# A change to a kernel

A Trainium2 kernel in Tile for eight cores. Each change is traced through the code before it is run; then its result is given, and at the end why.

## The inputs

From the reference program:

~~~python
D_MODEL = 1024
BATCH = 1
SEQ = 1024
DEPTH = 2
GRID_W = 64
ATTN_Q_HEADS = 8
ATTN_KV_HEADS = 2
ATTN_HEAD_DIM = 64
ATTN_WIDTH = ATTN_Q_HEADS * ATTN_HEAD_DIM
ATTN_KV_WIDTH = ATTN_KV_HEADS * ATTN_HEAD_DIM
Q_BLOCK = 128
RET_HEADS = 4
RET_HEAD_DIM = 128
RET_WIDTH = RET_HEADS * RET_HEAD_DIM
RET_CHUNK = 128
N_BRANCHES = 2
ROPE_THETA = 10000.0
EPS = 1e-6
IN_SPLITS = (ATTN_WIDTH, ATTN_KV_WIDTH, ATTN_KV_WIDTH, ATTN_WIDTH,
             RET_WIDTH, RET_WIDTH, RET_WIDTH, RET_WIDTH, N_BRANCHES * D_MODEL)
D_IN = sum(IN_SPLITS)
kernel_name = "hybrid_gqa_retention_gated_encoder"
_drawn_inputs = setup_float32
def setup_float32(seed: int = 0) -> dict:
    key = jax.random.key(0)
    ks = jax.random.split(key, 14)
    f32 = jnp.float32
    x = jax.random.normal(ks[0], (BATCH, SEQ, D_MODEL), f32)
    norm_g = 1.0 + 0.02 * jax.random.normal(ks[1], (DEPTH, D_MODEL), f32)
    w_in = jax.random.normal(ks[2], (DEPTH, D_MODEL, D_IN), f32) * D_MODEL ** -0.5
    attn_q_norm = 1.0 + 0.02 * jax.random.normal(ks[3], (DEPTH, ATTN_HEAD_DIM), f32)
    attn_k_norm = 1.0 + 0.02 * jax.random.normal(ks[4], (DEPTH, ATTN_HEAD_DIM), f32)
    base_logit = jnp.log(2.0 ** (5.0 + jnp.arange(RET_HEADS, dtype=f32)) - 1.0)
    ret_decay_fwd = base_logit[None] + 0.1 * jax.random.normal(ks[5], (DEPTH, RET_HEADS), f32)
    ret_decay_bwd = base_logit[None] + 0.1 * jax.random.normal(ks[6], (DEPTH, RET_HEADS), f32)
    ret_gn_w = 1.0 + 0.02 * jax.random.normal(ks[7], (DEPTH, RET_WIDTH), f32)
    w_branch_attn = jax.random.normal(ks[8], (DEPTH, ATTN_WIDTH, D_MODEL), f32) * ATTN_WIDTH ** -0.5
    w_branch_ret = jax.random.normal(ks[9], (DEPTH, RET_WIDTH, D_MODEL), f32) * RET_WIDTH ** -0.5
    w_out = jax.random.normal(ks[10], (DEPTH, D_MODEL, D_MODEL), f32) * D_MODEL ** -0.5
    final_norm_g = 1.0 + 0.02 * jax.random.normal(ks[11], (D_MODEL,), f32)
    return {"x": x, "norm_g": norm_g, "w_in": w_in, "attn_q_norm": attn_q_norm,
            "attn_k_norm": attn_k_norm, "ret_decay_fwd": ret_decay_fwd,
            "ret_decay_bwd": ret_decay_bwd, "ret_gn_w": ret_gn_w,
            "w_branch_attn": w_branch_attn, "w_branch_ret": w_branch_ret,
            "w_out": w_out, "final_norm_g": final_norm_g}
def setup_float32(seed=0):
    import zlib
    import numpy as np
    out = dict(_drawn_inputs(seed))
    spreads = {}
    factors = {'norm_g': 2.789,
     'attn_q_norm': 8.0,
     'attn_k_norm': 8.0,
     'ret_gn_w': 6.353,
     'final_norm_g': 2.831}
    for name, (base, spread) in spreads.items():
        noise = np.random.default_rng([zlib.crc32(name.encode()), seed]).standard_normal(out[name].shape)
        drawn = base * np.exp(spread * noise) if base else spread * noise
        out[name] = __import__('jax').numpy.asarray(drawn.astype(out[name].dtype))
    for name, factor in factors.items():
        out[name] = (out[name] * factor).astype(out[name].dtype)
    return out
def setup_inputs():
    return {k: jnp.asarray(v).astype(jnp.bfloat16) for k, v in setup_float32(0).items()}
~~~

## The kernel

This version passes the check below. Parts that the changes do not touch are left out, as marked.

~~~python
import numpy as np
from concourse import mybir, bass
from concourse.masks import make_identity
from concourse.libnrt import PhysicalAddress, get_dma_mask_from_physical, logical_to_physical_core_id
F32 = mybir.dt.float32
F16 = mybir.dt.float16
BF16 = mybir.dt.bfloat16
ALU = mybir.AluOpType
ACT = mybir.ActivationFunctionType
AX = mybir.AxisListType
P = 128
NR = 8
EPS = 1e-6
GROUP = [list(range(NR))]
QA, KA, VA, GA, QR, KR, VR, GR, GM = 0, 512, 640, 768, 1280, 1792, 2304, 2816, 3328
OFF_K, OFF_V, OFF_KR, OFF_VR, PAY = 0, 256, 388, 900, 1412
def input_shard_spec():
    return {"x": (None, ("core_a", "core_b"), None)}
def rope_tables():
    s = np.arange(1024)
    row, col = (s // 64).astype(np.float64), (s % 64).astype(np.float64)
    parts = []
    for hd in (64, 128):
        da = hd // 2
        inv = 10000.0 ** (-np.arange(0, da, 2) / da)
        ang = np.stack([row[:, None] * inv, col[:, None] * inv], axis=1)
        c, sn = np.cos(ang), np.sin(ang)
        parts.append(np.stack([c, c], axis=2).reshape(1024, hd))
        parts.append(np.stack([-sn, sn], axis=2).reshape(1024, hd))
    return np.concatenate(parts, axis=1).astype(np.float16)
# ... lines 31 to 45 left out
def kernel(tc, ins, outs):
    nc = tc.nc
    V, S, G, T = nc.vector, nc.scalar, nc.gpsimd, nc.tensor
# ... lines 49 to 54 left out
    def after(d, ins_):
        tc.add_manual_dep(d.ins, ins_.ins.name,
                          mybir.DependencyInfo(mybir.DependencyClass.Sync, mybir.DependencyReason.DATA),
                          reason="load after exchange")
    def ld(out, in_, depth=2):
        d = nc.sync.dma_start(out=out, in_=in_)
        if len(dma_log) >= depth:
            tc.add_manual_dep(d.ins, dma_log[-depth].ins.name,
                              mybir.DependencyInfo(mybir.DependencyClass.Sync, mybir.DependencyReason.DATA),
                              reason="bounded loads in flight")
        dma_log.append(d)
        return d
# ... lines 67 to 77 left out
    ):
        def t1k(shape, name):
            return tp.tile(shape, F16, name=name, tag="t1k", bufs=14)
        def t2k(shape, dt, name):
            return tp.tile(shape, dt, name=name, tag="t2k", bufs=3)
        rope = cp.tile([P, 2, 384], F16, name="rope")
        rk = cp.tile([P, 16], F32, name="rk")
        gn_rows = cp.tile([16, P], BF16, name="gn_rows")
        qkw = cp.tile([P, 2, 2, 64], BF16, name="qkw")
        dec = cp.tile([P, 2, 8], BF16, name="dec")
        gnw = cp.tile([P, 2, 512], BF16, name="gnw")
        fng = cp.tile([P, 1024], BF16, name="fng")
        xb = [sp.tile([P, 1024], BF16, name=f"xb{m}", tag=("tgL", "tgs")[m]) for m in range(2)]
# ... lines 91 to 98 left out
        def wload(src, los, n, tag="w", depth=2, cut=1):
            t = wp.tile([P, 8, 2 * n], BF16, name="wt", tag=tag, bufs=2 if tag == "wkv" else 8)
            v = src.rearrange("(k p) c -> p k c", p=P)
            for k in range(0, 8, 8 // cut):
                for r, lo in enumerate(los):
                    ks = slice(k, k + 8 // cut)
                    ld(t[:, ks, r * n:(r + 1) * n], v[:, ks, bass.ds(lo + par * n, n)], depth)
            return t
        def load_layer(l):
# ... lines 108 to 118 left out
            for b in range(2):
                d[f"gm{b}"] = wp.tile([P, 8, 512], BF16, name="wt", tag="w")
# ... lines 121 to 124 left out
        def load_gm(l, d, b, i):
            v = w_in[l].rearrange("(k p) c -> p k c", p=P)[:, i * 4:i * 4 + 4, bass.ds(GM + b * 1024 + par * 512, 512)]
            return ld(d[f"gm{b}"][:, i * 4:i * 4 + 4, :], v)
        def load_late(l, d, gate):
# ... lines 129 to 134 left out
            for nm, src in (("wba", w_ba[l]), ("wbr", w_br[l])):
                t = wp.tile([P, 2, 4, 512], BF16, name="wt", tag="w")
# ... lines 137 to 143 left out
            for j, c in ((0, par * 512), (1, (1 - par) * 512)):
                t = wp.tile([P, 4, 1024], BF16, name="wt", tag="w")
# ... lines 146 to 149 left out
        ident32 = cp.tile([P, P], F32, name="ident32")
        ident = cp.tile([P, P], F16, name="ident")
        identb = cp.tile([16, 16], BF16, name="identb")
        mhalf = cp.tile([P, 8], F32, name="mhalf")
        kscale = cp.tile([P, 1], F32, name="kscale")
        wz = cp.tile([P, 512], F16, name="wz")
        V.memset(wz[:], 0.0)
        ones = cp.tile([P, P], F16, name="ones")
# ... lines 158 to 160 left out
        iot = sp.tile([P, 5, P], F32, name="iot", tag="AT", bufs=2)
# ... lines 162 to 164 left out
        pay = [cp.tile([P, PAY], F16, name=f"pay{l}") for l in range(2)]
        every = cp.tile([P, NR, OFF_KR], F16, name="every")
        evp = cp.tile([P, 2, PAY - OFF_KR], F16, name="evp")
        evs = cp.tile([P, 2, 3, 256], F16, name="evs")
        qw = cp.tile([P, 4, 3, P], F16, name="qw")
        lgs = cp.tile([P, 8], F32, name="lgs")
        lgt = cp.tile([P, 4, 2], F32, name="lgt")
        kexp = cp.tile([P, 2, 4, 2], F32, name="kexp")
        kd = cp.tile([P, 2, 2, 2, 2], F16, name="kd")
        qT = cp.tile([P, 8, P], F16, name="qT")
        qrT = cp.tile([P, 4, P], F16, name="qrT")
        ug = cp.tile([P, 2, 512], F16, name="ug")
        tgR = cp.tile([P, 2, 512], F16, name="tgR")
        hTr = cp.tile([P, 1026], F16, name="hTr")
        rsc = cp.tile([P, 2, 3], F32, name="rsc")
        nmz = cp.tile([P, 8, 65], F16, name="nmz")
# ... lines 181 to 186 left out
        def keep_warm(n, pool=None):
            ps = po_.tile([P, 512], F32, name="pso") if pool is None else pool.tile([P, 512], F32, name="psf")
            for _ in range(n):
                T.matmul(ps[:], lhsT=wz[:, 0:P], rhs=wz[:], start=True, stop=True)
        junk1 = cp.tile([P, 1], F32, name="junk1")
        lg = cp.tile([P, 16], F32, name="lg")
        l1 = cp.tile([P, 16], F32, name="l1")
        nlg = cp.tile([P, 16], F32, name="nlg")
        gT = cp.tile([P, 16], F32, name="gT")
        dpos = cp.tile([P, 5, P], F16, name="dpos")
        dneg = cp.tile([P, 5, P], F16, name="dneg")
        dm = cp.tile([P, 4, 5, P], F16, name="dm")
        atab = cp.tile([P, 2, 2, 2, 2, 64], F16, name="atab")
        x = cp.tile([P, 1024], F32, name="x")
        x16 = cp.tile([P, 1024], F16, name="x16")
        ssx = cp.tile([P, 2, 4], F32, name="ssx")
        def make_atab(l, t):
            sc = 0.125 if t == 0 else 1.0
            w_ = qkw[:, t, l, :]
            wv = w_.rearrange("p (a f j) -> p a f j", a=2, f=2)
            for m in range(2):
                V.scalar_tensor_tensor(atab[:, l, t, m, 0, :], rope[:, m, 0:64], sc, w_, ALU.mult, ALU.mult)
                sv = rope[:, m, 64:128].rearrange("p (a f j) -> p a f j", a=2, f=2)
                ov = atab[:, l, t, m, 1, :].rearrange("p (a f j) -> p a f j", a=2, f=2)
                for f in range(2):
                    V.scalar_tensor_tensor(ov[:, :, f, :], sv[:, :, f, :], sc, wv[:, :, 1 - f, :], ALU.mult, ALU.mult)
        def rstd_x(l):
            r = tp.tile([P, 8], F32, name="rs", bufs=4)
            G.tensor_tensor(r[:, 0:1], ssx[:, l, 2:3], mhalf[:, 0:1], ALU.pow)
            return r
        def rel_pos(dst, c, op):
            V.tensor_scalar(dst[:, 0:2], iot[:, 0:2], rk[:, c:c + 1], 0.0, ALU.add, op)
            for d in range(2, 5):
                V.tensor_scalar(dst[:, d], iot[:, d], rk[:, c + d:c + d + 1], 0.0, ALU.add, op)
        class Masks:
            def __init__(self, l):
                self.l, self.ne, self.nm, self.t = l, 0, 0, []
            def exp(self, n=1):
                for _ in range(n):
                    h, b = divmod(self.ne, 2)
                    i = self.l * 4 + h
                    e = tp.tile([P, 5, P], F16, name="eb" if b else "ef", bufs=2)
                    if b:
                        S.activation(e[:], dneg[:], ACT.Exp, scale=nlg[:, 8 + i:9 + i])
                    else:
                        S.activation(e[:], dpos[:], ACT.Exp, scale=lg[:, i:i + 1])
                    self.t.append(e)
                    self.ne += 1
            def combine(self, n=2, eng=None):
                for _ in range(n):
                    h, m = divmod(self.nm, 2)
                    if m:
                        ef, eb = self.t[2 * h:2 * h + 2]
                        (eng or G).tensor_tensor(dm[:, h], ef[:], eb[:], ALU.mult)
                    self.nm += 1
        masks = [Masks(l) for l in range(2)]
        def rstd_ms(ss, n, inv):
            ms = tp.tile([P, 8], F32, name="ms", bufs=4)
            r = tp.tile([P, 8], F32, name="rs", bufs=4)
            V.tensor_scalar(ms[:, 0:n], ss, inv, EPS, ALU.mult, ALU.add)
            with tc.high_priority():
                G.tensor_tensor(r[:, 0:n], ms[:, 0:n], mhalf[:, 0:n], ALU.pow)
            return r
        def rope_rot(dst, t, tabc, tabs, nh, hd):
            a = t1k([P, 512], "ra")
            b = t1k([P, 512], "rb")
            n = nh * hd
            q = hd // 4
            av = a[:, 0:n].rearrange("p (h d) -> p h d", h=nh)
            tv = t.rearrange("p (h d) -> p h d", h=nh)
            V.tensor_tensor(av, tv, tabc.unsqueeze(1).to_broadcast([P, nh, hd]), ALU.mult)
            t5 = t.rearrange("p (h a f j) -> p h a f j", h=nh, a=2, f=2)
            b5 = b[:, 0:n].rearrange("p (h a f j) -> p h a f j", h=nh, a=2, f=2)
            s4 = tabs.rearrange("p (a f j) -> p a f j", a=2, f=2)
            for f in range(2):
                V.tensor_tensor(
                    b5[:, :, :, f, :], t5[:, :, :, 1 - f, :],
                    s4[:, :, f, :].unsqueeze(1).to_broadcast([P, nh, 2, q]), ALU.mult)
            return lambda: V.tensor_tensor(dst, a[:, 0:n], b[:, 0:n], ALU.add)
        def sumsq(src, ss_col, eng, first=0.0):
            junk = t2k([P, 1024], F16, "junk")
            n = src.shape[-1]
            if eng == "act":
                S.activation(junk[:, 0:n], src, ACT.Square, scale=1.0 / 32, accum_out=ss_col)
            else:
                V.tensor_tensor_reduce(junk[:, 0:n], src, src, 1.0 / 1024, first, ALU.mult, ALU.add, ss_col)
        def x_T(pt, src, ks=range(8)):
            for k in ks:
                T.matmul(pt[:, k, :], lhsT=src[:, k * P:(k + 1) * P], rhs=ident[:], start=True, stop=True)
        def x_out(pt, l, dst, cuts):
            dv = dst[:, 0:1024].rearrange("p (k q) -> p k q", k=8)
            for a, b in cuts:
                o = V.tensor_tensor(dv[:, a:b], pt[:, a:b],
                                    gT[:, l * 8 + a:l * 8 + b].unsqueeze(2).to_broadcast([P, b - a, P]), ALU.mult)
            return o
        def rs_half(m, r):
            V.tensor_copy(out=rsc[:, m, 0:1], in_=r)
            V.tensor_scalar(rsc[:, m, 1:2], r, 0.5, None, ALU.mult)
            V.tensor_scalar(rsc[:, m, 2:3], r, P ** -0.5, None, ALU.mult)
        def each_arm():
            for arm in tc.SwitchCoreId([mybir.EngineType.Pool], n=256):
                lg_ = arm.logical
                r = lg_ % 8
                pd = logical_to_physical_core_id(lg_ - r + (r ^ 1), arm.node_id_4, trn_type="TRN2")
                yield r % 2, arm.pa, PhysicalAddress.from_phys(pd)
        def fused_pair(cc, sem, moves):
            for p_, me, peer in each_arm():
                ts = []
                for k, (dst, src0, src1) in enumerate(moves):
                    n = 8 // len(moves)
                    m0 = ((1 << n) - 1) << (k * n)
                    ts.append(bass.RemoteDMATransfer(
                        dma_engine_mask=m0, src=src0, dst=bass.Dst(dst(p_), rid=me.rid, pnc=me.pnc, write_sem=sem.sem)))
                    ts.append(bass.RemoteDMATransfer(
                        dma_engine_mask=m0 << 8, src=src1, dst=bass.Dst(dst(p_), rid=peer.rid, pnc=peer.pnc, write_sem=sem.sem)))
                cc.remote_dma_fused(ts)
        def to_peer(cc, sem, dst, src):
            for p_, me, peer in each_arm():
                cc.remote_dma(dst, src, remote_sem=sem, pid=peer.pnc, routing_id=peer.rid, dma_engine_mask=0xffff)
        dflat = dec[:].rearrange("p a b -> p (a b)")
        V.tensor_scalar(l1[:], dflat, -1.0, None, ALU.mult)
        V.tensor_tensor(l1[:], l1[:], dflat, ALU.min)
        S.activation(l1[:], l1[:], ACT.Exp)
        S.activation(l1[:], l1[:], ACT.Ln, bias=1.0)
        S.activation(junk1[:], kscale[:], ACT.Exp)
        V.tensor_copy(out=ident[:], in_=ident32[:])
        V.tensor_copy(out=identb[:], in_=ident32[0:16, 0:16])
        gps = pb.tile([P, 16], BF16, name="psb")
        keep_warm(9)
        T.transpose(gps[:], gn_rows[:], identb[:])
        for l in range(2):
            w = wl
            shared = [every[:], evp[:], evs[:], qT[:], qrT[:], ug[:], tgR[:], hTr[:]]
            mk = masks[l]
            with tc.collective(replica_groups=GROUP, shared_outs=shared, sems=8) as cc:
                hTp = hTr
                if l == 0:
                    hTo = sp.tile([P, 1026], F16, name="hTo")
                    hTp = sp.tile([P, 1026], F16, name="hTp", tag="goT")
                    ss0 = tp.tile([P, 8], F32, name="ss", bufs=4)
                    ss1 = tp.tile([P, 8], F32, name="ss", bufs=4)
                    pts = [pa.tile([P, 8, P], F32, name="psa") for m in range(2)]
                    for m in range(2):
                        x_T(pts[m], xb[m])
                    keep_warm(4)
                    V.tensor_copy(out=gT[:], in_=gps[:])
                    x_out(pts[0], 0, hTo, ((0, 2), (2, 5), (5, 8)))
                    sumsq(xb[0][:], ss0[:, 0:1], "act")
                    sumsq(xb[1][:], ss1[:, 0:1], "act")
                    x_out(pts[1], 0, hTp, ((0, 2), (2, 5), (5, 8)))
                    V.tensor_scalar(lg[:], dflat, 0.0, None, ALU.min)
                    V.tensor_tensor(lg[:], lg[:], l1[:], ALU.subtract)
                    V.tensor_scalar(nlg[:], lg[:], -1.0, None, ALU.mult)
                    r0 = rstd_ms(ss0[:, 0:1], 1, 1.0)
                    rel_pos(dpos, 0, ALU.max)
                    rs_half(0, r0[:, 0:1])
                    r1 = rstd_ms(ss1[:, 0:1], 1, 1.0)
                    rel_pos(dneg, 5, ALU.min)
                    rs_half(1, r1[:, 0:1])
                    mk.exp(1)
                    G.tensor_copy(out=x[:], in_=xb[0][:])
                hTs = (hTo, hTp)
                def zmm(nm, m, c0, n, ps, ks=range(8)):
                    for k in ks:
                        T.matmul(ps, lhsT=hTs[m][:, k * P:(k + 1) * P], rhs=w[nm][:, k, c0:c0 + n], start=(k == 0), stop=(k == 7))
                if l == 1:
                    keep_warm(1)
                    kps = po_.tile([P, 512], F32, name="pso")
                    q0 = pb.tile([P, 1, 512], F32, name="psb")
                    zmm("kv", 0, 0, 128, kps[:, 0:128], range(0, 4))
                    zmm("q", 0, 0, 512, q0[:, 0], range(0, 2))
                    x_T(pt, x16, range(6, 8))
                    r = rstd_x(0)
                    h_done = x_out(pt, l, hTo, ((6, 8),))
                    zmm("q", 0, 0, 512, q0[:, 0], range(2, 6))
                    zmm("kv", 0, 0, 128, kps[:, 0:128], range(4, 8))
                    zmm("q", 0, 0, 512, q0[:, 0], range(6, 8))
                    V.tensor_copy(out=hTo[:, 1024:1025], in_=r[:, 0:1])
                    V.tensor_tensor(hTo[:, 1025:1026], r[:, 0:1], hTo[:, 1024:1025], ALU.subtract)
                    rs_half(0, r[:, 0:1])
                    to_peer(cc, cc.sems[4], hTr[:], hTo[:])
                    cc.wait_inc(cc.sems[4], 16, acquire=[hTr[:]])
                    for a, n in ((768, 256), (0, 512), (512, 256)):
                        V.scalar_tensor_tensor(x[:, a:a + n], po[a][:, 0:n], 0.5, x[:, a:a + n], ALU.mult, ALU.add)
                    for i in range(2):
                        after(load_gm(1, w, 1, i), h_done)
                def gmm(b, m, ps, us=range(8)):
                    for u in us:
                        cb = u // 2
                        for k in range(u % 2 * 4, u % 2 * 4 + 4):
                            T.matmul(ps[:, cb * P:(cb + 1) * P], lhsT=w[f"gm{b}"][:, k, cb * P:(cb + 1) * P],
                                     rhs=hTn[:, m, k * P:(k + 1) * P], start=(k == 0), stop=(k == 7))
                hTn = sp.tile([P, 2, 1024], F16, name="hTn")
                rb = sp.tile([P, 2, P], F16, name="rb")
                dg = [None] * 2
                def r_diag(m):
                    dg[m] = tp.tile([P, P], F16, name="dg")
                    V.tensor_scalar(dg[m][:], ident[:], rsc[:, m, 0:1], None, ALU.mult)
                def r_rows():
                    pt = pb.tile([P, 2, P], F32, name="psb")
                    for m in range(2):
                        T.matmul(pt[:, m, :], lhsT=ones[:], rhs=dg[m][:], start=True, stop=True)
                    S.copy(rb[:], pt[:])
                def h_norm(m):
                    V.tensor_tensor(hTn[:, m].rearrange("p (k q) -> p k q", k=8),
                                    hTs[m][:, 0:1024].rearrange("p (k q) -> p k q", k=8),
                                    rb[:, m].unsqueeze(1).to_broadcast([P, 8, P]), ALU.mult)
                py = pay[l]
                if l == 1:
                    G.memset(qT[64:65], 0.0)
                qs = sp.tile([P, 2, 4, P], F16, name="qs")
                ugs = sp.tile([P, 2, 512], F16, name="ugs", tag="mT")
                qro, qrr, kr_ = [None] * 2, [None] * 2, [None] * 2
                def sq_red(z, nh):
                    n = nh * 64
                    sq = t2k([P, 512], F32, "sq")
                    S.activation(sq[:, 0:n].rearrange("p (h d) -> p h d", h=nh), z, ACT.Square)
                    ss = tp.tile([P, 8], F32, name="ss", bufs=4)
                    return sq, ss
                def red_ms(sq, ss, nh):
                    V.tensor_reduce(ss[:, 0:nh], sq[:, 0:nh * 64].rearrange("p (h d) -> p h d", h=nh), AX.X, ALU.add)
                    return rstd_ms(ss[:, 0:nh], nh, 1.0 / 64)
                def q_copy(m, ps):
                    zq = t1k([P, 512], "zk")
                    S.activation(zq[:], ps[:, 0], ACT.Copy, scale=rsc[:, m, 0:1])
                    return zq
                def q_rope(m, zq):
                    qn = t1k([P, 256], "qn")
                    qrr[m] = t1k([P, 256], "krr")
                    adds = [rope_rot(qn[:], zq[:, 0:256], atab[:, l, 0, m, 0, :], atab[:, l, 0, m, 1, :], 4, 64),
                            rope_rot(qrr[m][:], zq[:, 256:512], rope[:, m, 128:256], rope[:, m, 256:384], 2, P)]
                    for add in adds:
                        add()
                    return qn
                def q_scale(m, qn, rs):
                    qro[m] = t1k([P, 256], "qro")
                    V.tensor_tensor(
                        qro[m][:].rearrange("p (h d) -> p h d", h=4), qn[:].rearrange("p (h d) -> p h d", h=4),
                        rs[:, 0:4].unsqueeze(2).to_broadcast([P, 4, 64]), ALU.mult)
                def q_T(m):
                    pt = pb.tile([P, 4, P], F16, name="psb")
                    for h in range(2):
                        T.transpose(pt[:, 2 + h, :], qro[m][:, h * P:(h + 1) * P], ident[:])
                    for h in range(2):
                        T.transpose(pt[:, h, :], qrr[m][:, h * P:(h + 1) * P], ident[:])
                    return S.copy(qs[:, m], pt[:])
                def kr_copy(m, ps):
                    zr = t1k([P, 256], "zr")
                    S.activation(zr[:], ps[:, 0, 0:256], ACT.Copy, scale=rsc[:, m, 2:3])
                    S.activation(py[:, OFF_VR + m * 256:OFF_VR + (m + 1) * 256], ps[:, 0, 256:512], ACT.Copy,
                                 scale=rsc[:, m, 0:1])
                    kr_[m] = t1k([P, 256], "krr")
                    return zr
                def kr_rope(m, zr):
                    return rope_rot(kr_[m][:], zr[:], rope[:, m, 128:256], rope[:, m, 256:384], 2, P)
                def kr_T():
                    pt = pb.tile([P, 2, 2, P], F16, name="psb")
                    for m in range(2):
                        for h in range(2):
                            T.transpose(pt[:, m, h, :], kr_[m][:, h * P:(h + 1) * P], ident[:])
                    return S.copy(py[:, OFF_KR:OFF_KR + 512].rearrange("p (m g q) -> p m g q", m=2, g=2), pt[:])
                kdec = [None] * 2
                def k_dec(m):
                    kdec[m] = t1k([P, 2, 2, P], "kdec")
                    V.tensor_tensor(kdec[m][:], kr_[m][:].rearrange("p (h d) -> p h d", h=2).unsqueeze(1).to_broadcast([P, 2, 2, P]),
                                    kd[:, :, l, :, m].unsqueeze(3).to_broadcast([P, 2, 2, P]), ALU.mult)
                def state():
                    ps = pb.tile([P, 2, 2, P], F32, name="psb")
                    for a in range(2):
                        for hh in range(2):
                            for m in range(2):
                                o = OFF_VR + m * 256 + hh * P
                                T.matmul(ps[:, a, hh, :], lhsT=kdec[m][:, a, hh, :], rhs=py[:, o:o + P],
                                         start=(m == 0), stop=(m == 1))
                    st = sp.tile([P, 2, 256], F16, name="st")
                    S.copy(st[:].rearrange("p a (h e) -> p a h e", h=2), ps[:])
                    for arm in tc.SwitchCoreId([mybir.EngineType.Pool], n=256):
                        lg_ = arm.logical
                        r = lg_ % 8
                        c = r // 2
                        ts, load = [], [0] * 16
                        me = logical_to_physical_core_id(lg_, arm.node_id_4, trn_type="TRN2")
                        for k in range(8):
                            ck = k // 2
                            if ck == c:
                                continue
                            ph = logical_to_physical_core_id(lg_ - r + k, arm.node_id_4, trn_type="TRN2")
                            to = PhysicalAddress.from_phys(ph)
                            can = get_dma_mask_from_physical(me, ph)
                            two = sorted((e for e in range(16) if can >> e & 1), key=lambda e: load[e])[:2]
                            for e in two:
                                load[e] += 1
                            ts.append(bass.RemoteDMATransfer(
                                dma_engine_mask=sum(1 << e for e in two), src=st[:, 0 if c < ck else 1, :],
                                dst=bass.Dst(evs[:, r % 2, (c - ck) % 4 - 1, :], rid=to.rid, pnc=to.pnc,
                                             write_sem=cc.sems[7].sem)))
                        cc.remote_dma_fused(ts)
                    cc.wait_inc(cc.sems[7], 12, acquire=[evs[:]])
                def gg_act(m, ps):
                    th = t2k([P, 512], F32, "th")
                    S.activation(th[:], ps[:], ACT.Tanh, scale=rsc[:, m, 1:2])
                    return th
                def gg_mul(m, ps, th):
                    V.scalar_tensor_tensor(ugs[:, m], th[:], 1.0, ps[:], ALU.add, ALU.mult)
                def qslot():
                    return pa.tile([P, 2, 512], F32, name="psa")
                if l == 0:
                    kps = po_.tile([P, 512], F32, name="pso")
                zk = t1k([P, 2, 128], "zk")
                def k_sq():
                    for m in range(2):
                        S.activation(zk[:, m], kps[:, m * P:(m + 1) * P], ACT.Copy, scale=rsc[:, m, 0:1])
                    r_ = sq_red(zk[:, :, 0:64], 2)
                    G.tensor_copy(out=py[:, OFF_V:OFF_V + 132].rearrange("p (m c) -> p m c", m=2)[:, :, 0:64], in_=zk[:, :, 64:128])
                    return r_
                def k_rope():
                    kn = t1k([P, 2, 64], "kn")
                    adds = [rope_rot(kn[:, m], zk[:, m, 0:64], atab[:, l, 1, m, 0, :], atab[:, l, 1, m, 1, :], 1, 64)
                            for m in range(2)]
                    for add in adds:
                        add()
                    return kn
                def k_out():
                    kro = t1k([P, 2, 64], "kro")
                    V.tensor_tensor(kro[:], kn[:], rsk[:, 0:2].unsqueeze(2).to_broadcast([P, 2, 64]), ALU.mult)
                    return kro
                def k_send():
                    pt = pb.tile([P, 4, P], F16, name="psb")
                    T.transpose(pt[:, 0, :], kro[:].rearrange("p m d -> p (m d)"), ident[:])
                    for m in range(2):
                        S.copy(py[0:64, OFF_K + m * P:OFF_K + (m + 1) * P], pt[m * 64:(m + 1) * 64, 0, :])
                    with tc.high_priority():
                        return cc.remote_dma_broadcast_einops(every[:], py[:, 0:OFF_KR], remote_sem=cc.sems[0],
                                                              repeat="R p f -> S p R f")
                def q_sq(zq):
                    return sq_red(zq[:, 0:256].rearrange("p (h d) -> p h d", h=4), 4)
                if l == 0:
                    q0, q1 = qslot(), qslot()
# ... lines 525 to 533 left out
                    r_diag(1)
                    make_atab(0, 1)
                    rq0 = red_ms(*sq0, 4)
                    make_atab(0, 0)
                    sk = k_sq()
                    sq1 = q_sq(zq1)
                    r_rows()
                    mk.exp(1)
                    r0_ = qslot()
                    zmm("kr", 0, 0, 512, r0_[:, 0])
                    zr0 = kr_copy(0, r0_)
                    rsk = red_ms(*sk, 2)
                    lv = lg[:].rearrange("p (al s hh) -> p al s hh", s=2, hh=2)
                    G.tensor_scalar(lgt[:], lv[:, :, 0, :], rk[:, 11:12], None, ALU.mult)
                    G.tensor_scalar(lgs[:].rearrange("p (al hh) -> p al hh", hh=2), lv[:, :, 1, :], rk[:, 10:11], None, ALU.mult)
                    G.tensor_tensor(lgs[:], lgs[:], lgt[:].rearrange("p al hh -> p (al hh)"), ALU.add)
                    for a in range(2):
                        G.tensor_tensor(kexp[:, a], lgs[:, a * 4:a * 4 + 4].unsqueeze(2).to_broadcast([P, 4, 2]),
                                        rk[:, 12 + 2 * a:14 + 2 * a].unsqueeze(1).to_broadcast([P, 4, 2]), ALU.mult)
                    kn = k_rope()
                    rq1 = red_ms(*sq1, 4)
                    kro = k_out()
                    qn0 = q_rope(0, zq0)
# ... lines 557 to 559 left out
                else:
# ... lines 561 to 567 left out
                    r_diag(0)
                    V.tensor_tensor(rsc[:, 1, 0:1], hTr[:, 1024:1025], hTr[:, 1025:1026], ALU.add)
                    V.tensor_scalar(rsc[:, 1, 1:2], rsc[:, 1, 0:1], 0.5, None, ALU.mult)
                    V.tensor_scalar(rsc[:, 1, 2:3], rsc[:, 1, 0:1], P ** -0.5, None, ALU.mult)
                    sk = k_sq()
                    r_diag(1)
# ... lines 574 to 583 left out
                g0_ = pf.tile([P, 512], F32, name="psf")
# ... lines 585 to 602 left out
                else:
# ... lines 604 to 614 left out
                    g1_ = pf.tile([P, 512], F32, name="psf")
# ... lines 616 to 628 left out
                if l == 1:
                    g1_ = pf.tile([P, 512], F32, name="psf")
# ... lines 631 to 653 left out
                goT = sp.tile([P, 8, P], F16, name="goT", tag="goT")
                goa = sp.tile([P, 512], F16, name="goa")
                tgL = sp.tile([P, 2, 512], F16, name="tgL", tag="tgL")
                tgs = sp.tile([P, 2, 512], F16, name="tgs", tag="tgs")
                qp = {}
                def qk1(g, h, red=True):
                    ps = qp[g, h] = pa.tile([P, 2, 512], F32, name="psa")
                    for j in range(2):
                        T.matmul(ps[:, j], lhsT=qT[:, g * 4 + h, :],
                                 rhs=ev[:, g + 4 * j:g + 4 * j + 3:2, OFF_K:OFF_K + 256], start=True, stop=True)
                    if red:
                        qk1_max(g, h)
                def qk1_max(g, h):
                    V.tensor_reduce(nmz[:, g * 4 + h, 64:65], qp[g, h][:], AX.XY, ALU.max, negate=True)
                def nm_T(g):
                    pt = pb.tile([P, 4, P], F16, name="psb")
                    for h in range(4):
                        T.transpose(pt[0:65, h, :], nmz[:, g * 4 + h, :], ident[:])
                    V.tensor_copy(out=qT[64:65, g * 4:g * 4 + 4, :], in_=pt[64:65])
                PT = [None, None]
                def qk2(g, bs):
                    if PT[g] is None:
                        PT[g] = sp.tile([P, 4, 2, 4, P], F16, name="PT", tag="PT", bufs=2)
                    for b in bs:
                        j, m = b // 2, b % 2
                        ps = pf.tile([P, 512], F32, name="psf")
                        o = OFF_K + m * P
                        T.matmul(ps[:], lhsT=ev[:, 2 * j + g, o:o + P],
                                 rhs=qT[:, g * 4:g * 4 + 4, :], start=True, stop=True)
                        S.activation(PT[g][:, j, m].rearrange("p h q -> p (h q)"), ps[:], ACT.Exp)
                def av(g):
                    poa = po_.tile([P, 4, 65], F32, name="pso") if g == 0 else pa.tile([P, 4, 65], F32, name="psa")
                    for h in range(4):
                        for j in range(4):
                            for m in range(2):
                                o = OFF_V + m * 66
                                T.matmul(poa[:, (0, 2, 1, 3)[h], :], lhsT=PT[g][:, j, m, h, :], rhs=ev[:, 2 * j + g, o:o + 65],
                                         start=(j == 0 and m == 0), stop=(j == 3 and m == 1))
                    return poa
                def av_out(g, poa, fill=lambda h: None):
                    rec = tp.tile([P, 4, 1], F32, name="rec")
                    V.reciprocal(rec[:], poa[:, :, 64:65])
                    fill(0)
                    fill(1)
                    oa = t1k([P, 4, 64], "oa")
                    V.tensor_tensor(oa[:], poa[:, :, 0:64], rec[:].to_broadcast([P, 4, 64]), ALU.mult)
                    fill(2)
                    fill(3)
                    V.scalar_tensor_tensor(goa[:, g * 256:(g + 1) * 256], oa[:].rearrange("p h d -> p (h d)"),
                                           rsc[:, 0, 0:1], ug[:, g, 0:256], ALU.mult, ALU.mult)
                def goa_T(g):
                    pt = pb.tile([P, 2, P], F16, name="psb")
                    for k in range(2):
                        T.transpose(pt[:, k, :], goa[:, g * 256 + k * P:g * 256 + (k + 1) * P], ident[:])
                    S.copy(goT[:, g * 2:g * 2 + 2, :], pt[:])
                ATs = [None, None]
                def ret_s():
                    pr = pa.tile([P, 2, 2, 2, P], F32, name="psa")
                    for s in range(2):
                        for m in range(2):
                            for hh in range(2):
                                o = (m * 2 + hh) * P
                                T.matmul(pr[:, s, m ^ s, hh, :], lhsT=evp[:, s, o:o + P], rhs=qrT[:, s * 2 + hh, :],
                                         start=True, stop=True)
                    return pr
                def ret_m(s, pr):
                    hs = slice(2 * s, 2 * s + 2)
                    ATs[s] = sp.tile([P, 2, 2, P], F16, name="AT", tag="AT", bufs=2)
                    V.tensor_tensor(ATs[s][:], pr[:, s], dm[:, hs, 0:2].rearrange("p h b q -> p b h q"), ALU.mult)
                    V.tensor_tensor(qw[:, hs], dm[:, hs, 2:5], qrT[:, hs].unsqueeze(2).to_broadcast([P, 2, 3, P]), ALU.mult)
                def ret_av(s, por, hs=(0, 1)):
                    for hh in hs:
                        for m in range(2):
                            o = OFF_VR - OFF_KR + m * 256 + hh * P
                            T.matmul(por[:, s * 2 + hh, :], lhsT=ATs[s][:, m ^ s, hh, :], rhs=evp[:, s, o:o + P],
                                     start=(m == 0), stop=False)
                        for d in range(3):
                            T.matmul(por[:, s * 2 + hh, :], lhsT=qw[:, s * 2 + hh, d, :], rhs=evs[:, s, d, hh * P:(hh + 1) * P],
                                     start=False, stop=(d == 2))
                def gm_out(m, b, ps):
                    S.activation((tgL, tgs)[m][:, b], ps[:], ACT.Tanh, scale=0.5)
                if l == 0:
                    mk.exp(1)
                qk1(0, 0)
                qk1(0, 1)
                ps = po_.tile([P, 512], F32, name="pso")
                gmm(0, 1, ps, range(0, 4))
                state()
                qk1(0, 2)
                gg_mul(0, g0_, th0)
                gmm(0, 1, ps, range(4, 8))
                gm_out(1, 0, ps)
                to_peer(cc, cc.sems[3], tgR[:, 0], tgs[:, 0])
                cc.wait_inc(cc.sems[3], 16, acquire=[tgR[:, 0]])
                qk1(0, 3)
                gg_mul(1, g1_, gg_act(1, g1_))
# ... lines 750 to 753 left out
                pg = po_.tile([P, 512], F32, name="pso")
                qk1(1, 0, False)
                gmm(0, 0, pg, range(0, 4))
                nm_T(0)
                qk1_max(1, 0)
                qk1(1, 1)
                gmm(0, 0, pg, range(4, 5))
                mk.combine(1)
                qk2(0, (0,))
                gmm(0, 0, pg, range(5, 6))
                qk2(0, (1,))
                gmm(0, 0, pg, range(6, 7))
                qk1(1, 2)
                qk2(0, (2,))
                if l == 0:
                    mk.combine(1)
                gmm(0, 0, pg, range(7, 8))
                qk2(0, (3,))
                gm_out(0, 0, pg)
                qk1(1, 3)
                qk2(0, (4,))
                pr = ret_s()
                qk2(0, (5,))
                qk2(0, (6,))
                mk.combine(1)
                nm_T(1)
                gmp = pa.tile([P, 512], F32, name="psa")
                gmm(1, 1, gmp, range(0, 2))
                qk2(0, (7,))
                ret_m(0, pr)
                if l == 0:
                    mk.combine(1)
                qk2(1, (0,))
                gmm(1, 1, gmp, range(2, 3))
                qk2(1, (1,))
                poa0 = av(0)
                ret_m(1, pr)
                av_out(0, poa0)
                qk2(1, (2,))
                gmm(1, 1, gmp, range(3, 4))
                qk2(1, (3,))
                por = po_.tile([P, 4, P], F32, name="pso")
# ... lines 796 to 799 left out
                qk2(1, (5,))
                gmm(1, 1, gmp, range(4, 5))
                qk2(1, (6,))
                gmm(1, 1, gmp, range(5, 6))
                qk2(1, (7,))
                ugw = sp.tile([P, 4, P], F16, name="ugw")
                if l == 0:
                    V.tensor_scalar(gnw[:], gnw[:], 0.5, None, ALU.mult)
                G.tensor_tensor(ugw[:].rearrange("p (s h) c -> p s (h c)", s=2), ug[:, :, 256:512],
                                gnw[:, l, :].rearrange("p (s c) -> p s c", s=2), ALU.mult)
                ret_av(1, por)
                nx = masks[1] if l == 0 else None
                orr = t2k([P, 4, P], F32, "orr")
                S.copy(orr[:], por[:])
                poa1 = av(1)
                gmm(1, 1, gmp, range(6, 8))
                gor = sp.tile([P, 4, P], F16, name="gor")
                bst = tp.tile([P, 4, 6], F32, name="bst")
                mv = tp.tile([P, 4, 2], F32, name="mv")
                for h in range(2):
                    V.bn_stats(bst[:, h, :], orr[:, h, :])
                def stats(h):
                    if h == 0:
                        V.bn_stats(bst[:, 2, :], orr[:, 2, :])
                    elif h == 2:
                        V.bn_stats(bst[:, 3, :], orr[:, 3, :])
# ... lines 826 to 828 left out
                if l == 0:
                    nx.exp(1)
                gmq = po_.tile([P, 512], F32, name="pso")
                gmm(1, 0, gmq, range(0, 4))
                goa_T(1)
                gm_out(1, 1, gmp)
                to_peer(cc, cc.sems[6], tgR[:, 1], tgs[:, 1])
                cc.wait_inc(cc.sems[6], 16, acquire=[tgR[:, 1]])
                rr = rstd_ms(mv[:, :, 1], 4, 1.0)
                yr = t2k([P, 4, P], F32, "yr")
                for h in range(4):
                    V.scalar_tensor_tensor(yr[:, h, :], orr[:, h, :], mv[:, h, 0:1], ugw[:, h, :], ALU.subtract, ALU.mult)
                rr2 = tp.tile([P, 4], F32, name="rr2")
                V.tensor_scalar(rr2[:], rr[:, 0:4], rsc[:, 0, 0:1], None, ALU.mult)
                V.tensor_tensor(gor[:], yr[:], rr2[:].unsqueeze(2).to_broadcast([P, 4, P]), ALU.mult)
                pa_t, pr_t = [None] * 2, [None] * 2
                def branch(nm, c, cbs=range(4)):
                    i = 0 if nm == "wba" else 1
                    if cbs[0] == 0:
                        (pa_t, pr_t)[i][c] = (pf, pa)[i].tile([P, 512], F32, name=("psf", "psa")[i])
                    t = (pa_t, pr_t)[i][c]
                    for cb in cbs:
                        for k in range(4):
                            T.matmul(t[:, cb * P:(cb + 1) * P], lhsT=w[nm][:, c, k, cb * P:(cb + 1) * P],
                                     rhs=goT[:, 4 * i + k, :], start=(k == 0), stop=(k == 3))
                gmm(1, 0, gmq, range(4, 6))
                branch("wba", 1)
                branch("wba", 0, range(2))
                tg = (tgL, tgR)
                m0 = [t1k([P, 512], "m0") for c in range(2)]
                m1 = [t1k([P, 512], "m1") for c in range(2)]
                mm = [t1k([P, 512], "mm") for c in range(2)]
                if l == 0:
                    nx.exp(2)
                pt = pb.tile([P, 4, P], F16, name="psb")
                for k in range(4):
                    T.transpose(pt[:, k, :], gor[:, k, :], ident[:])
                S.copy(goT[:, 4:8, :], pt[:])
                branch("wba", 0, range(2, 4))
                for c in (1, 0):
                    V.scalar_tensor_tensor(m0[c][:], tg[c][:, 0], 1.0, pa_t[c][:], ALU.add, ALU.mult)
                if l == 0:
                    make_atab(1, 1)
                    make_atab(1, 0)
                gmm(1, 0, gmq, range(6, 8))
                gm_out(0, 1, gmq)
                branch("wbr", 1)
                if l == 0:
                    nx.exp(1)
                    nx.combine()
                def merge(c, a, b):
                    cs = slice(a * P, b * P)
                    V.scalar_tensor_tensor(m1[c][:, cs], tg[c][:, 1, cs], 1.0, pr_t[c][:, cs], ALU.add, ALU.mult)
                    V.tensor_tensor(mm[c][:, cs], m0[c][:, cs], m1[c][:, cs], ALU.add)
                def w_out(c, a, n):
                    for k in range(4):
                        T.matmul(po[a][:, 0:n], lhsT=mm[c][:, k * P:(k + 1) * P], rhs=w[f"wo{c}"][:, k, a:a + n],
                                 start=(c == 1 and k == 0), stop=(c == 0 and k == 3))
                if l == 0:
                    pt = pa.tile([P, 8, P], F32, name="psa")
                pw = pa.tile([P, 2, 512], F32, name="psa")
                po = {0: pf.tile([P, 512], F32, name="psf"), 512: pf.tile([P, 512], F32, name="psf"), 768: pw[:, 0]}
# ... lines 891 to 899 left out
                if l == 0:
                    nx.combine()
                    hTo = sp.tile([P, 1026], F16, name="hTo")
                xo = x16 if l == 0 else x
                def x_add(a, b, col):
                    V.scalar_tensor_tensor(xo[:, a:b], po[a][:, 0:b - a], 0.5, x[:, a:b], ALU.mult, ALU.add)
                    if col == 2:
                        ms = ssx[:, l, 3:4]
                        G.tensor_scalar(ms, ssx[:, l, 0:1], EPS, ssx[:, l, 1:2], ALU.add, ALU.add)
                        sumsq(xo[:, a:b], ssx[:, l, 2:3], "dve", ms)
                    else:
                        sumsq(xo[:, a:b], ssx[:, l, col:col + 1], "dve" if col + l == 2 else "act")
# ... lines 912 to 914 left out
                if l == 1:
                    xf = sp.tile([P, 1024], F32, name="xf", tag="AT", bufs=2)
                    G.tensor_tensor(xf[:, 0:384], x[:, 0:384], fng[:, 0:384], ALU.mult)
                if l == 0:
                    x_T(pt, x16, range(6))
                    x_out(pt, 1, hTo, ((0, 4), (4, 6)))
                w_out(0, 768, 256)
                x_add(768, 1024, 2)
                if l == 0:
                    nx.exp(2)
        ysend = sp.tile([P, 1024], BF16, name="ysend", tag="tgL")
# ... lines 926 to 928 left out
        for a in (0, 256, 768):
            V.tensor_scalar(ysend[:, a:a + 256], xf[:, a:a + 256], r[:, 0:1], None, ALU.mult)
        yr_ = [wp.tile([P, 7, 256], BF16, name="yr_", tag="w") for a in range(4)]
        parts = [(yr_[i], i * 256, slice(p, p + 64)) for i in range(4) for p in (0, 64)]
# ... lines 933 to 953 left out
~~~

## The check

Each version is built for the chip and then run in the instruction-level simulator with its race detector on. The run must end, and the outputs must be finite and agree with the reference within bounds. A version can fail by a data race, a semaphore race, a deadlock, NaN or inf, wrong values, a read of memory that it has not written, or a refusal by the build. The simulator fills memory that was never written with NaN and refuses most reads of bytes that still belong to an earlier tile. Tile gives a tile its slot at its first write; tiles of one tag take their slots in the order in which the code first writes them, while other ready work may be reordered; a deadlock over slots is found when the kernel is built. The race detector takes semaphore waits and drains, with what follows from them, as order. Queue order serves between TensorE's matmuls and transposes, except in the row-tile case below; on another engine it does not order a compute instruction's write after an earlier compute instruction's read, whatever the distance. It also counts as data races, when nothing orders them, two engines on one PSUM bank and 32-partition quadrant, reads included; two matmuls from different row tiles of one tiling mode into one bank and quadrant; and two Pool instructions in which different Q7 cores both read or both write the same 16 partitions, the cores being counted from each operand's start partition. A wait on an engine's compute instruction covers its earlier compute instructions. Most reads of SBUF or PSUM bytes last written under another tensor's name are refused, padding included.

## Change 1, to the kernel above

~~~diff
--- before.py
+++ after.py
@@ -282,7 +282,7 @@
         def rs_half(m, r):
             V.tensor_copy(out=rsc[:, m, 0:1], in_=r)
             V.tensor_scalar(rsc[:, m, 1:2], r, 0.5, None, ALU.mult)
-            V.tensor_scalar(rsc[:, m, 2:3], r, P ** -0.5, None, ALU.mult)
+            return V.tensor_scalar(rsc[:, m, 2:3], r, P ** -0.5, None, ALU.mult)
         def each_arm():
             for arm in tc.SwitchCoreId([mybir.EngineType.Pool], n=256):
                 lg_ = arm.logical
@@ -325,15 +325,25 @@
                     hTp = sp.tile([P, 1026], F16, name="hTp", tag="goT")
                     ss0 = tp.tile([P, 8], F32, name="ss", bufs=4)
                     ss1 = tp.tile([P, 8], F32, name="ss", bufs=4)
-                    pts = [pa.tile([P, 8, P], F32, name="psa") for m in range(2)]
+                    V.tensor_copy(out=gT[:], in_=gps[:])
+                    pts = [[pf.tile([P, 4, P], F32, name="psf") for i in range(2)],
+                           [pb.tile([P, 4, P], F32, name="psb"), po_.tile([P, 4, P], F32, name="pso")]]
                     for m in range(2):
-                        x_T(pts[m], xb[m])
-                    keep_warm(4)
-                    V.tensor_copy(out=gT[:], in_=gps[:])
-                    x_out(pts[0], 0, hTo, ((0, 2), (2, 5), (5, 8)))
+                        for k in range(8):
+                            T.matmul(pts[m][k // 4][:, k % 4, :], lhsT=xb[m][:, k * P:(k + 1) * P], rhs=ident[:],
+                                     start=True, stop=True)
+                    wps = pa.tile([P, 512], F32, name="psa")
+                    for _ in range(4):
+                        T.matmul(wps[:], lhsT=wz[:, 0:P], rhs=wz[:], start=True, stop=True)
+                    def x_out2(m, dst):
+                        dv = dst[:, 0:1024].rearrange("p (k q) -> p k q", k=8)
+                        for i in range(2):
+                            V.tensor_tensor(dv[:, 4 * i:4 * i + 4], pts[m][i][:],
+                                            gT[:, 4 * i:4 * i + 4].unsqueeze(2).to_broadcast([P, 4, P]), ALU.mult)
+                    x_out2(0, hTo)
                     sumsq(xb[0][:], ss0[:, 0:1], "act")
                     sumsq(xb[1][:], ss1[:, 0:1], "act")
-                    x_out(pts[1], 0, hTp, ((0, 2), (2, 5), (5, 8)))
+                    x_out2(1, hTp)
                     V.tensor_scalar(lg[:], dflat, 0.0, None, ALU.min)
                     V.tensor_tensor(lg[:], lg[:], l1[:], ALU.subtract)
                     V.tensor_scalar(nlg[:], lg[:], -1.0, None, ALU.mult)
@@ -342,7 +352,7 @@
                     rs_half(0, r0[:, 0:1])
                     r1 = rstd_ms(ss1[:, 0:1], 1, 1.0)
                     rel_pos(dneg, 5, ALU.min)
-                    rs_half(1, r1[:, 0:1])
+                    rs_done = rs_half(1, r1[:, 0:1])
                     mk.exp(1)
                     G.tensor_copy(out=x[:], in_=xb[0][:])
                 hTs = (hTo, hTp)
@@ -350,7 +360,6 @@
                     for k in ks:
                         T.matmul(ps, lhsT=hTs[m][:, k * P:(k + 1) * P], rhs=w[nm][:, k, c0:c0 + n], start=(k == 0), stop=(k == 7))
                 if l == 1:
-                    keep_warm(1)
                     kps = po_.tile([P, 512], F32, name="pso")
                     q0 = pb.tile([P, 1, 512], F32, name="psb")
                     zmm("kv", 0, 0, 128, kps[:, 0:128], range(0, 4))
@@ -544,7 +553,7 @@
                     zr0 = kr_copy(0, r0_)
                     rsk = red_ms(*sk, 2)
                     lv = lg[:].rearrange("p (al s hh) -> p al s hh", s=2, hh=2)
-                    G.tensor_scalar(lgt[:], lv[:, :, 0, :], rk[:, 11:12], None, ALU.mult)
+                    after(G.tensor_scalar(lgt[:], lv[:, :, 0, :], rk[:, 11:12], None, ALU.mult), rs_done)
                     G.tensor_scalar(lgs[:].rearrange("p (al hh) -> p al hh", hh=2), lv[:, :, 1, :], rk[:, 10:11], None, ALU.mult)
                     G.tensor_tensor(lgs[:], lgs[:], lgt[:].rearrange("p al hh -> p (al hh)"), ALU.add)
                     for a in range(2):
@@ -734,10 +743,11 @@
                     S.activation((tgL, tgs)[m][:, b], ps[:], ACT.Tanh, scale=0.5)
                 if l == 0:
                     mk.exp(1)
+                ps = po_.tile([P, 512], F32, name="pso")
+                gmm(0, 1, ps, range(0, 2 - 2 * l))
                 qk1(0, 0)
                 qk1(0, 1)
-                ps = po_.tile([P, 512], F32, name="pso")
-                gmm(0, 1, ps, range(0, 4))
+                gmm(0, 1, ps, range(2 - 2 * l, 4))
                 state()
                 qk1(0, 2)
                 gg_mul(0, g0_, th0)
@@ -769,7 +779,6 @@
                     mk.combine(1)
                 gmm(0, 0, pg, range(7, 8))
                 qk2(0, (3,))
-                gm_out(0, 0, pg)
                 qk1(1, 3)
                 qk2(0, (4,))
                 pr = ret_s()
@@ -780,6 +789,7 @@
                 gmp = pa.tile([P, 512], F32, name="psa")
                 gmm(1, 1, gmp, range(0, 2))
                 qk2(0, (7,))
+                gm_out(0, 0, pg)
                 ret_m(0, pr)
                 if l == 0:
                     mk.combine(1)
@@ -835,7 +845,7 @@
                 to_peer(cc, cc.sems[6], tgR[:, 1], tgs[:, 1])
                 cc.wait_inc(cc.sems[6], 16, acquire=[tgR[:, 1]])
                 rr = rstd_ms(mv[:, :, 1], 4, 1.0)
-                yr = t2k([P, 4, P], F32, "yr")
+                yr = t1k([P, 4, P], "yr")
                 for h in range(4):
                     V.scalar_tensor_tensor(yr[:, h, :], orr[:, h, :], mv[:, h, 0:1], ugw[:, h, :], ALU.subtract, ALU.mult)
                 rr2 = tp.tile([P, 4], F32, name="rr2")
@@ -867,9 +877,8 @@
                 branch("wba", 0, range(2, 4))
                 for c in (1, 0):
                     V.scalar_tensor_tensor(m0[c][:], tg[c][:, 0], 1.0, pa_t[c][:], ALU.add, ALU.mult)
-                if l == 0:
-                    make_atab(1, 1)
-                    make_atab(1, 0)
+                    if l == 0:
+                        make_atab(1, c)
                 gmm(1, 0, gmq, range(6, 8))
                 gm_out(0, 1, gmq)
                 branch("wbr", 1)
~~~

### Trace

1. Hunks in order.
 - `rs_half` now returns its last VectorE instruction.
 - The layer 0 x transposes move from two `psa` tiles of 4 KiB to four 2 KiB tiles: two `psf`, one `psb`, one `pso`. The warm-up goes to a `psa` tile, and the `gT` copy moves ahead.
 - `rs_done` is kept.
 - `keep_warm(1)` in layer 1 goes.
 - The `lgt` GpSimd op gains a dependency on `rs_done`.
 - Part of `gmm(0, 1, ps, ...)` moves before `qk1(0, 0)`.
 - `gm_out(0, 0, pg)` moves after `qk2(0, (7,))`.
 - `yr` goes from `t2k` F32 to `t1k` F16.
 - `make_atab(1, c)` moves into the `m0` loop.

2. Transposes: sizes and accumulate bits. `[P, 4, P]` F32 is 4*128*4 = 2048 bytes, one bank, the same size as the `[P, 512]` tiles of those tags. For m=0, k=0 writes tile 0 column block 0, k=3 block 3, k=4 tile 1 block 0, and k=7 tile 1 block 3. Each matmul has `start=True, stop=True`. The Trainium skill's PSUM page says that a first-matmul flag clears bits of the whole bank and not data, so block 0 survives the later starts, because nothing accumulates there.

3. Transposes: slots. Does `pts[1][0]` wait for ever on `gps` in `psb`? The reader `V.tensor_copy(out=gT[:], in_=gps[:])` is now written before it and needs only the `gn_rows` transpose, so `gps` is released. The `pso` tile of `keep_warm(9)` has no reader and ends with its matmuls. At least two `psf` slots exist, since `po = {0: pf.tile(...), 512: pf.tile(...)}` keeps two live. All four tiles are read by `x_out2` before `kps` or `r_rows` reuse those tags. `wps` has no reader and frees its `psa` slot.

4. `x_out2` covers k 0..3 and 4..7 of `dv` for both destinations, so columns 0..1023 are written. `gT[:, 0:4]` and `gT[:, 4:8]` match layer 0. One operand is in PSUM and one in SBUF, which VectorE may take.

5. Removal of `keep_warm(1)`: that tile was written and never read. Its slot wait on the earlier `pso` tile passes to the first `zmm("kv", ...)` matmul into `kps`. `gmq`, the last printed `pso` tile before it, is read by `gm_out(0, 1, gmq)`, which does not depend on `kps`.

6. New edge: `after(d, ins_)` makes the `lgt` op wait for `rs_done`. `rs_done` needs `r1`, whose `pow` is an earlier GpSimd op that needs `ss1`. Nothing on that chain reads `lgt`. The name is bound and used under `l == 0` only. No cycle arises.

7. `gmm` split. In layer 0 `range(0, 2)` runs u=0 (cb 0, k 0..3) and u=1 (k 4..7, stop at 7), then `range(2, 4)` runs cb 1, and the later call runs u=4..7. In layer 1 the first range is empty and the second is 0..3. Every accumulation group opens once and closes before another in that bank. The inputs `hTn` and `w["gm0"]` have no printed writer among the crossed lines.

8. `gm_out(0, 0, pg)` later: does a `pso` tile get written before it? The next one is `poa0 = av(0)`, written after `qk2(1, (1,))`, which still follows. `nm_T` uses `psb` and `gmp` uses `psa`. Its result `tgL[:, 0]` is read only at `m0[0]`. This one closes.

9. `make_atab(1, c)` runs for c=1 then 0, the same calls as before. `atab[:, 1]` is still written before layer 1 reads it.

10. `yr` space: `[P, 4, P]` F16 is 1024 bytes, the size of `[P, 512]` F16 already in the tag. Of the 14 slots, `m0`, `m1` and `mm` are first written after `yr`, and `yr` is released by the `gor` multiply, which needs no later tile. `t2k` loses a user.

11. `yr` range: does `(orr - mean) * ugw` fit F16, whose largest finite value is 65504? `yr` is formed before `rr2` applies the group-norm factor and the row factor `rsc[:, 0, 0:1]`, so both factors are still raw.

12. Size of `orr`. `norm_g` is scaled by 2.789 and `w_in` has spread D_MODEL^-0.5, so normalised projections have spread about 2.8. `kr_copy` scales k by `rsc[:, m, 2:3]`, which includes P^-0.5. A score then has spread about 2.8*2.8 = 7.8, and with v about 22 per term. The decays are about 1 - 2^-(5+h). The squared weights of the two directions sum to about 32, 64, 128 and, at most, 256 terms, so `orr` has spread of roughly 120 to 350. No line divides it before `yr`.

13. Size of `ugw` in layer 0. `gg_mul` forms `(th + 1) * ps` with `ps` not multiplied by the row factor; only the tanh input has `scale=rsc[:, m, 1:2]`. With x near 1, `ps` has spread 2.8 and positive values are about doubled. `gnw` is 6.353*0.5 = 3.18. `ugw` on the open side has scale 2*2.8*3.18 = 18. The product scale in the slowest-decay head is 350*18 = 6300, so 65504 needs about 10.4 times it. Among about 131000 values of a head that is a borderline tail.

14. Size in layer 1. `x_out(pt, 1, hTo, ...)` takes the residual without its row factor; `hTo[:, 1024:1025]` carries that separately. Layer 0 adds a retention branch whose `gor` is about 6.35 times a silu of rms 2, near 12.7. After `w_br`, a sigmoid gate of rms near 0.6 and `w_out` that is about 7 to 8, so the residual has rms near 8. `ps` then has spread about 22, and `ugw` a scale of 2*22*3.18 = 140, which F16 still holds. The product is 120*140 = 17000 in the fastest-decay head and 350*140 = 49000 in the slowest. Values past 65504 need a normal product above only about 1.3 to 3.9, which happens in many elements of every row block.

15. What follows from the overflow: conversion to F16 gives inf in `yr`. `V.tensor_tensor(gor[:], yr[:], rr2...)` keeps inf. `T.transpose(pt[:, k, :], gor[:, k, :], ident[:])` and the `branch("wbr", ...)` matmuls pass it on, inf times zero or inf minus inf being NaN. The F32 tile held these values with room, and the small `rr2` brought them back afterwards.

16. Ranking: the slots, banks, order edges and accumulation groups close on the printed lines. The storage type of `yr` does not: overflow is possible in layer 0 and practically certain in layer 1, on every schedule. The estimate has a margin of several times in layer 1, and its weak point is only the rough size of the residual. The forecast is inf, then NaN, from `yr`.

Verdict before the run: it produces NaN or inf (chance of passing: 6 in 100).

### Result

The version produced NaN or inf.

~~~text
concourse.bass_interp.WorkerFailure: Worker process crashed during simulation: 3 (exit code 1)
Worker 3 raised bass_rust.NonfiniteError: yr_2512 has 2 nonfinite elements, 0.0030517578125%
~~~

## Trying a fix

Steps 11 to 15 found this: worker 3's `yr_2512` has 2 nonfinite of 128*512 = 65536 F16 elements, the printed 0.0030517578125%. A repair must bound `yr` before the F16 store; applying `rr2` there, ahead of `ugw`, does so and keeps the `t1k` tile.

~~~diff
--- before.py
+++ after.py
@@ -847,9 +847,9 @@
                 rr = rstd_ms(mv[:, :, 1], 4, 1.0)
                 yr = t1k([P, 4, P], "yr")
-                for h in range(4):
-                    V.scalar_tensor_tensor(yr[:, h, :], orr[:, h, :], mv[:, h, 0:1], ugw[:, h, :], ALU.subtract, ALU.mult)
                 rr2 = tp.tile([P, 4], F32, name="rr2")
                 V.tensor_scalar(rr2[:], rr[:, 0:4], rsc[:, 0, 0:1], None, ALU.mult)
-                V.tensor_tensor(gor[:], yr[:], rr2[:].unsqueeze(2).to_broadcast([P, 4, P]), ALU.mult)
+                for h in range(4):
+                    V.tensor_scalar(yr[:, h, :], orr[:, h, :], mv[:, h, 0:1], rr2[:, h:h + 1], ALU.subtract, ALU.mult)
+                V.tensor_tensor(gor[:], yr[:], ugw[:], ALU.mult)
                 pa_t, pr_t = [None] * 2, [None] * 2
                 def branch(nm, c, cbs=range(4)):
~~~

A group-normalised value over 128 columns is at most about 11.3, and the row factor is of order one or below, so `yr` fits F16. `gor` is the same product as before and keeps its range. `yr` now also waits for the `pow` behind `rr`, which needs no later `t1k` tile, so no slot cycle is added. Rounding stays at F16 level. The remaining risk is a second fault hidden behind the inf. Chance of passing: 88 in 100.

The patched version passed the check.

The run confirms that `yr` in `F16` passes once `rr2` enters before `ugw`; the patched version was not run on a chip. The patch cures the fault and keeps the `t1k` tile. The four `yr` operations now wait for the `pow` behind `rr`; before, only `rr2` and, through it, `gor` did. Bounding `yr` is not the only possible repair: an `F32` tile, as before the change, also holds the raw product. The change's other hunks passed together, none tested alone. The bound of 11.3 takes `mv` as mean and variance, whose computation is left out.

## Why change 1 failed

The rule that decides the case comes from the code's dtype: an intermediate stored in `F16` must fit within 65504 in size where it is stored, whatever a later factor would do to it. Before the change, `t2k([P, 4, P], F32, "yr")` held the raw product, and `rr2` brought it into range before the `F16` store in `gor`. In layer 0 the row factor is near 1, so there it is `rr` that shrinks the product.

On a chip the run is harmed too: an `F16` tile cannot hold the value, and `gor`, the transposes and `branch("wbr", ...)` use it. The failing version was not run there.

The trace in hindsight. Steps 11 to 13 decided it, and they hold: `yr` was formed before both normalising factors, and step 13 found a borderline tail in layer 0, which a count of two elements fits. Recounted: 65504 / 6300 is 10.4, 65504 / 49000 is 1.34 and 65504 / 17000 is 3.85. Step 14, "many elements of every row block", rests on a guessed residual of rms near 8; the message does not name the layer, so this is neither confirmed nor refuted. Step 15's NaN was not reached. The patched version differs from the failing one only in the lines that form `yr`, `rr2` and `gor`, so the doubts closed in steps 2 to 9 held in the simulator. The left-out lines around `ug` stay unseen.

To carry over. When an intermediate moves from F32 to F16, check whether it is formed before the normalising factors are applied, and multiply out its input scales, tails included, against 65504.
